# A change to a kernel

A Trainium2 kernel in Tile. Each change is traced through the code before it is run; then its result is given, and at the end why.

## The inputs

From the reference program:

~~~python
D_MODEL = 2048
BATCH = 1
SEQ = 256
DEPTH = 1
CONV_WIDTH = D_MODEL // 2
CONV_KERNEL = 31
SSM_WIDTH = D_MODEL // 2
SSM_GROUP = 16
SSM_GROUPS = SSM_WIDTH // SSM_GROUP
SSM_STATE = 64
N_BRANCHES = 2
IN_WIDTH = 2 * CONV_WIDTH + SSM_WIDTH + N_BRANCHES * D_MODEL
PEER_HEADS = 8
PEER_KEYS = 128
PEER_EXPERTS = PEER_KEYS * PEER_KEYS
PEER_QDIM = 256
PEER_HALF = PEER_QDIM // 2
PEER_TOPK = 16
PEER_TOKEN_BLOCK = 128
RMS_EPS = 1e-6
LN_EPS = 1e-5
DT_MIN = 1e-3
DT_MAX = 1e-1
DEPTH_2 = 2
CHUNK = 64
N_MIXERS = 2
EPS = 1e-6
A_HEADS = 16
A_HEAD_DIM = 128
A_INNER = A_HEADS * A_HEAD_DIM
CONV_K = 4
B_HEADS = 16
B_HEAD_DIM = 128
B_INNER = B_HEADS * B_HEAD_DIM
LEFT_CHUNKS = 8
BAND = (LEFT_CHUNKS + 1) * CHUNK
REL_CLIP = 256
_drawn_inputs = setup_inputs
def setup_inputs(seed=0):
    out = dict(first_inputs(seed))
    for name, value in second_inputs(seed + 1).items():
        if name != "x":
            out[name + "_2"] = value
    return out
def setup_inputs(seed=0):
    import zlib
    import numpy as np
    out = dict(_drawn_inputs(seed))
    spreads = {}
    factors = {'b_gate': 6.134,
     'conv_ln_b': 4.147,
     'ssm_a_re': 8.0,
     'ssm_b_re': 2.775,
     'ssm_b_im': 2.827,
     'ssm_c_re': 2.778,
     'ssm_c_im': 2.892,
     'norm_w_2': 3.129,
     'a_out_norm_w_2': 5.368,
     'b_q_norm_w_2': 8.0,
     'b_k_norm_w_2': 8.0}
    for name, (base, spread) in spreads.items():
        noise = np.random.default_rng([zlib.crc32(name.encode()), seed]).standard_normal(out[name].shape)
        drawn = base * np.exp(spread * noise) if base else spread * noise
        out[name] = __import__('jax').numpy.asarray(drawn.astype(out[name].dtype))
    for name, factor in factors.items():
        out[name] = (out[name] * factor).astype(out[name].dtype)
    return out
~~~

## The kernel

This version passes the check below. Parts that the changes do not touch are left out, as marked.

~~~python
import math
from contextlib import ExitStack
import numpy as np
import concourse.bass as bass
import concourse.tile as tile
from concourse import mybir
from concourse.masks import make_identity
F32 = mybir.dt.float32
F32R = mybir.dt.float32r
I32 = mybir.dt.int32
U32 = mybir.dt.uint32
F16 = mybir.dt.float16
# ... lines 13 to 16 left out
PSUM = bass.MemoryType.PSUM
DRAM = bass.MemoryType.DRAM
P = 128
# ... lines 20 to 44 left out
VEC = {}
# ... lines 46 to 68 left out
        for _ in range(n):
# ... lines 70 to 89 left out
    def tile(self, shape, dt, name):
        return self.pool.tile(shape, dt, name=name, tag="e")
class K:
    def __init__(self, ctx, tc, I, O, stop=None):
        self.ctx, self.tc, self.nc, self.I, self.O = ctx, tc, tc.nc, I, O
# ... lines 95 to 112 left out
        self.ident = c.tile([P, P], F32, name="ident")
# ... lines 114 to 132 left out
                self.marks["V"] = nc.vector.tensor_tensor(out=wl[:, e], in0=raw[:, e], in1=wh[:, e].bitcast(F32), op=ALU.subtract)
# ... lines 134 to 160 left out
        for _ in self.gemm_steps(pf, pieces, x):
# ... lines 162 to 169 left out
    def rsqrt(self, pool, v, shape, name, out=None):
# ... lines 171 to 185 left out
        ps = self.ips.tile([P, 512], F32, name="ts", tag="i")[:, :T].rearrange("p (a n) -> p a n", a=2)
# ... lines 187 to 192 left out
    def token_rsqrt(self, pool, ps, scale, eps, name, out=None):
# ... lines 194 to 201 left out
        ps = self.ips.tile([P, 512], F32, name="sp", tag="i")[:, :T]
        nc.tensor.matmul(ps, lhsT=self.ones, rhs=dg.rearrange("p a n -> p (a n)"), start=True, stop=True)
# ... lines 204 to 207 left out
        V = self.nc.vector
        V.tensor_scalar(out=f, in0=x, scalar1=-87.0, scalar2=88.0, op0=ALU.max, op1=ALU.min)
        V.tensor_scalar(out=n, in0=f, scalar1=1.0 / math.log(2.0), scalar2=MAGIC, op0=ALU.mult, op1=ALU.add)
        V.tensor_scalar(out=n, in0=n, scalar1=-MAGIC, scalar2=None, op0=ALU.add)
        hi = 0.693359375
        V.scalar_tensor_tensor(out=f, in0=n, scalar=-hi, in1=f, op0=ALU.mult, op1=ALU.add)
        V.scalar_tensor_tensor(out=f, in0=n, scalar=hi - math.log(2.0), in1=f, op0=ALU.mult, op1=ALU.add)
        V.tensor_scalar(out=p, in0=f, scalar1=1.0 / 5040, scalar2=None, op0=ALU.mult)
        for c in (1.0 / 720, 1.0 / 120, 1.0 / 24, 1.0 / 6, 0.5, 1.0):
            V.scalar_tensor_tensor(out=p, in0=p, scalar=c, in1=f, op0=ALU.add, op1=ALU.mult)
        V.tensor_scalar(out=n.bitcast(I32), in0=n, scalar1=127.0, scalar2=2.0**23, op0=ALU.add, op1=ALU.mult)
        V.scalar_tensor_tensor(out=out, in0=p, scalar=1.0, in1=n, op0=ALU.add, op1=ALU.mult)
    def first(self):
        tc = self.tc
        self.width = W1
        with ExitStack() as ctx:
            E = ctx.enter_context
# ... lines 225 to 243 left out
    def half_tile(self, name):
        t = self.half.tile([P, 4096], F32, name=name, tag="H")
# ... lines 246 to 248 left out
    def mixers(self):
        nc, tc, I = self.nc, self.tc, self.I
        with ExitStack() as ctx:
            E = ctx.enter_context
# ... lines 253 to 258 left out
            bt = self.big_tile("bt")
            x0 = bt[:, :4096].rearrange("p (k t) -> p k t", k=KT)
# ... lines 261 to 284 left out
            def scale():
# ... lines 286 to 291 left out
                for _ in range(3):
# ... lines 293 to 295 left out
                for _ in range(8):
# ... lines 297 to 301 left out
            xs = scale()
            p1 = block(17, xs)
            p2 = block(18, xs)
            for _ in xs:
# ... lines 306 to 321 left out
            for j in range(8):
# ... lines 323 to 328 left out
                nc.scalar.activation(g, g, AF.Tanh, scale=0.5)
# ... lines 330 to 340 left out
            ob, _ = VEC["bgate"]
            hb = c1.tile([P, 32], F32, name="hb")
            nc.gpsimd.tensor_scalar(out=hb, in0=self.vecs[:, ob : ob + 32], scalar1=0.5, scalar2=None, op0=ALU.mult)
            for j in range(32):
# ... lines 345 to 347 left out
                nc.scalar.activation(gt[:, j, :], g, AF.Tanh, scale=0.5, bias=hb[:, j : j + 1])
# ... lines 349 to 360 left out
            d0, _ = VEC["ssmd"]
# ... lines 362 to 366 left out
            for j in range(8):
                nc.scalar.copy(zh[:, j, :], y[:, j, :])
                nc.vector.tensor_tensor(out=zl[:, j, :], in0=y[:, j, :], in1=zh[:, j, :].bitcast(F32), op=ALU.subtract)
# ... lines 370 to 372 left out
            for j in range(16):
# ... lines 374 to 376 left out
                nc.scalar.activation(tg, pg, AF.Tanh, scale=0.5)
# ... lines 378 to 381 left out
                nc.scalar.copy(mh[:, j, :], m)
                nc.vector.tensor_tensor(out=ml[:, j, :], in0=m, in1=mh[:, j, :].bitcast(F32), op=ALU.subtract)
# ... lines 384 to 403 left out
    def split(self, x, g, xh, xl):
        nc = self.nc
        nc.scalar.activation(xh, x, AF.Copy, scale=g)
        nc.vector.scalar_tensor_tensor(out=xl, in0=x, scalar=g, in1=xh.bitcast(F32), op0=ALU.mult, op1=ALU.subtract)
# ... lines 408 to 415 left out
    def ssm_params(self, c1, cc, sp):
        nc, I = self.nc, self.I
        G = 32
# ... lines 419 to 423 left out
        par = tl(3 * G).rearrange("p (k g) -> p k g", k=3)
        nc.sync.dma_start(par, I["ssm_par"])
        cm = tl(2 * G * 16).rearrange("p (k g h) -> p k g h", k=2, g=G)
        nc.sync.dma_start(cm, I["ssm_c"])
        are, aim, ldt = par[:, 0, :], par[:, 1, :], par[:, 2, :]
        V = nc.vector
        dt = tl(G)
        self.exp(dt, ldt, tl(G), tl(G), tl(G))
        zr = tl(G)
        V.tensor_tensor(out=zr, in0=are, in1=dt, op=ALU.mult)
        r = c1.tile([P, G], F32, name="ssm_r")
        self.exp(r, zr, tl(G), tl(G), tl(G))
        f = tl(G)
        V.tensor_tensor(out=f, in0=aim, in1=dt, op=ALU.mult)
        V.tensor_scalar(out=f, in0=f, scalar1=1.0 / (2.0 * math.pi), scalar2=None, op0=ALU.mult)
        k = tl(G)
        V.tensor_scalar(out=k, in0=f, scalar1=MAGIC, scalar2=-MAGIC, op0=ALU.add, op1=ALU.add)
        f2 = c1.tile([P, G], F32, name="ssm_f")
        V.tensor_tensor(out=f2, in0=f, in1=k, op=ALU.subtract)
# ... lines 443 to 446 left out
        nc.gpsimd.memset(self.hpi, math.pi / 2)
        si, co, ab = tl(G), tl(G), tl(G)
        V.scalar_tensor_tensor(out=ab, in0=f, scalar=-1.0, in1=f, op0=ALU.mult, op1=ALU.max)
        nc.scalar.activation(si, f, AF.Sin, scale=TWO_PI)
        nc.scalar.activation(co, ab, AF.Sin, scale=-TWO_PI, bias=self.hpi)
        nr, ni = tl(G), tl(G)
        V.tensor_tensor(out=nr, in0=r, in1=co, op=ALU.mult)
        V.tensor_scalar(out=nr, in0=nr, scalar1=-1.0, scalar2=None, op0=ALU.add)
        V.tensor_tensor(out=ni, in0=r, in1=si, op=ALU.mult)
        den, t0 = tl(G), tl(G)
        V.tensor_tensor(out=den, in0=are, in1=are, op=ALU.mult)
        V.tensor_tensor(out=t0, in0=aim, in1=aim, op=ALU.mult)
        V.tensor_tensor(out=den, in0=den, in1=t0, op=ALU.add)
        V.reciprocal(out=den, in_=den)
        kr, ki = tl(G), tl(G)
        V.tensor_tensor(out=kr, in0=nr, in1=are, op=ALU.mult)
        V.tensor_tensor(out=t0, in0=ni, in1=aim, op=ALU.mult)
        V.tensor_tensor(out=kr, in0=kr, in1=t0, op=ALU.add)
        V.tensor_tensor(out=kr, in0=kr, in1=den, op=ALU.mult)
        V.tensor_tensor(out=ki, in0=ni, in1=are, op=ALU.mult)
        V.tensor_tensor(out=t0, in0=nr, in1=aim, op=ALU.mult)
        V.tensor_tensor(out=ki, in0=ki, in1=t0, op=ALU.subtract)
        V.tensor_tensor(out=ki, in0=ki, in1=den, op=ALU.mult)
        a1 = tl(G * 16).rearrange("p (g h) -> p g h", g=G)
        a2 = tl(G * 16).rearrange("p (g h) -> p g h", g=G)
        krb = kr.unsqueeze(2).to_broadcast([P, G, 16])
        kib = ki.unsqueeze(2).to_broadcast([P, G, 16])
        nc.gpsimd.memset(cc, 0.0)
        V.tensor_tensor(out=a1, in0=cm[:, 0], in1=krb, op=ALU.mult)
        V.tensor_tensor(out=a2, in0=cm[:, 1], in1=kib, op=ALU.mult)
        for h in range(2):
            s = slice(64 * h, 64 * h + 64)
            d = slice(16 * h, 16 * h + 16)
            V.tensor_tensor(out=cc[s, :, 0, d], in0=a1[s], in1=a2[s], op=ALU.subtract)
        V.tensor_tensor(out=a1, in0=cm[:, 0], in1=kib, op=ALU.mult)
        V.tensor_tensor(out=a2, in0=cm[:, 1], in1=krb, op=ALU.mult)
        for h in range(2):
            s = slice(64 * h, 64 * h + 64)
            d = slice(16 * h, 16 * h + 16)
            V.scalar_tensor_tensor(out=cc[s, :, 1, d], in0=a1[s], scalar=-1.0, in1=a2[s], op0=ALU.mult, op1=ALU.subtract)
        return r, f2
    def ssm_scan(self, c1, prm, u, y, cc, wk, bms, wb, wc):
        nc, I = self.nc, self.I
        V = nc.vector
# ... lines 491 to 499 left out
        def tables(g):
            x, t = xs[g % 4], tabs[g % 4]
            nc.scalar.activation(t[:, 0, :], it, AF.Identity, scale=f[:, g : g + 1], bias=self.magic)
            nc.scalar.activation(t[:, 0, :], t[:, 0, :], AF.Identity, scale=-1.0, bias=self.magic)
# ... lines 504 to 506 left out
            nc.scalar.activation(t[:, 1, :], x, AF.Sin, scale=TWO_PI)
            nc.scalar.activation(x, x, AF.Abs)
            self.last_sin = nc.scalar.activation(t[:, 0, :], x, AF.Sin, scale=-TWO_PI, bias=self.hpi)
            yield
        def scan(g):
# ... lines 512 to 516 left out
            cos = t[:, 0:1, :].to_broadcast([P, 2, T])
            sin = t[:, 1:2, :].to_broadcast([P, 2, T])
# ... lines 519 to 528 left out
            V.tensor_tensor(out=t1[:, 1, :], in0=t1[:, 1, :], in1=t2[:, 0, :], op=ALU.subtract)
            yield
            rb = r[:, g : g + 1].to_broadcast([P, T])
# ... lines 532 to 538 left out
            nc.gpsimd.tensor_tensor(out=t1[:, 0, :], in0=t1[:, 0, :], in1=t2[:, 1, :], op=ALU.subtract)
            nc.gpsimd.tensor_tensor(out=t1[:, 1, :], in0=t1[:, 1, :], in1=t2[:, 0, :], op=ALU.add)
            yield
        def outp(g, yp):
            for n in range(2):
                for i in range(2):
                    r0 = 32 * ((g + i) % 4)
                    nc.tensor.matmul(yp[r0 : r0 + 32, :], lhsT=cc[:, g + i, n, :], rhs=t1s[(g + i) % 5][:, n, :], start=n == 0, stop=n == 1, tile_position=(0, r0))
# ... lines 547 to 571 left out
        V = nc.vector
# ... lines 573 to 580 left out
    def conv_norm(self, sm, cy, ch, cl):
        nc = self.nc
        V = nc.vector
# ... lines 584 to 587 left out
        nc.scalar.activation(ms, mu, AF.Copy, scale=1.0 / 1024)
        yield
        def squares():
            for j in range(8):
                V.tensor_tensor(out=cy[:, j, :], in0=cy[:, j, :], in1=ms, op=ALU.subtract)
# ... lines 593 to 598 left out
        for j in range(8):
            V.tensor_tensor(out=cy[:, j, :], in0=cy[:, j, :], in1=rs, op=ALU.mult)
            nc.scalar.activation(cy[:, j, :], cy[:, j, :], AF.Silu, scale=self.vec("lng", j), bias=self.vec("lnb", j))
            nc.scalar.copy(ch[:, j, :], cy[:, j, :])
            V.tensor_tensor(out=cl[:, j, :], in0=cy[:, j, :], in1=ch[:, j, :].bitcast(F32), op=ALU.subtract)
        yield
    def conv_pe(self, c1, dg, glu, cy, dw, js):
# ... lines 606 to 608 left out
        nc.scalar.copy(dh, dw[:, n:, :])
        dl = c1.tile([P, len(js), 31], F32, name="dwl")
        nc.vector.tensor_tensor(out=dl, in0=dw[:, n:, :], in1=dh.bitcast(F32), op=ALU.subtract)
# ... lines 612 to 617 left out
        for j in js:
            g = dg.tile([P, 2, 30 + T], F32R, name="g", bufs=1)
            nc.scalar.copy(g[:, 0], glu[:, j, :])
            nc.vector.tensor_tensor(out=g[:, 1], in0=glu[:, j, :], in1=g[:, 0].bitcast(F32), op=ALU.subtract)
            yield
            ps = self.ips.tile([P, 512], F32, name="cps", tag="i")
            for k in range(31):
                d = [dg.tile([P, P], F32R, name="d%d" % i) for i in range(2)]
                nc.scalar.activation(d[0], self.ident, AF.Copy, scale=dh.bitcast(F32)[:, j - n, k : k + 1])
                nc.scalar.activation(d[1], self.ident, AF.Copy, scale=dl[:, j - n, k : k + 1])
# ... lines 628 to 636 left out
    def experts_in(self):
        nc, tc, I = self.nc, self.tc, self.I
        V = nc.vector
        with ExitStack() as ctx:
            E = ctx.enter_context
            self.ips = E(tc.tile_pool(name="ip2", bufs=1, space=PSUM))
# ... lines 643 to 653 left out
            bt = self.big_tile("btk")
# ... lines 655 to 658 left out
            tk = self.topk(sc, bt, ijg, iota)
            def score(k, q):
# ... lines 661 to 663 left out
                nc.scalar.copy(sc[:, :, k, :], pq)
# ... lines 665 to 704 left out
    def topk(self, sc, bt, ijg, iota):
        nc = self.nc
        V = nc.vector
        off = [0]
        def area(n):
            a = bt[:, off[0] : off[0] + n]
# ... lines 711 to 716 left out
        rep = [[area(P) for _ in range(2)] for _ in range(2)]
        cand = [area(256) for _ in range(2)]
        crep = [area(256) for _ in range(2)]
        LOW = -3.0e38
        def head(e):
# ... lines 722 to 725 left out
            for h in range(2):
                for c in range(2):
                    V.max_index(out=idx[:, h, e, c, 0:8], in_max=top[:, h, e, c, 0:8], in_values=sc[:, h, 2 * e + c, :])
                    V.match_replace(out=rep[h][c], in_to_replace=top[:, h, e, c, 0:8], in_values=sc[:, h, 2 * e + c, :], imm_value=LOW)
            yield
            for h in range(2):
                for c in range(2):
                    V.max(out=top[:, h, e, c, 8:16], in_=rep[h][c])
            yield
            for h in range(2):
                for c in range(2):
                    V.max_index(out=idx[:, h, e, c, 8:16], in_max=top[:, h, e, c, 8:16], in_values=rep[h][c])
            yield
            for h in range(2):
                a = top[:, h, e, 0, :].unsqueeze(2).to_broadcast([P, 16, 16])
                b = top[:, h, e, 1, :].unsqueeze(1).to_broadcast([P, 16, 16])
# ... lines 742 to 755 left out
        def last():
# ... lines 757 to 771 left out
            V.tensor_tensor(out=ex, in0=bb, in1=bb[:, :, 0:1].to_broadcast([P, 16, 16]), op=ALU.subtract)
            nc.scalar.activation(ex, ex, AF.Exp)
# ... lines 774 to 776 left out
            V.tensor_tensor(out=ex, in0=ex, in1=su.unsqueeze(2).to_broadcast([P, 16, 16]), op=ALU.mult)
            yield
            eqs = [area(1024).rearrange("p (e k a) -> p e k a", e=4, k=16) for _ in range(2)]
            ij = area(512).rearrange("p (c h e k) -> p c h e k", c=2, h=2, e=8)
            it = iota[:, 0:16].unsqueeze(1).unsqueeze(1).to_broadcast([P, 4, 16, 16])
            for c, sel in ((0, af), (1, bf)):
                for h in range(2):
                    s = sel[:, h * P : h * P + P].rearrange("p (e k) -> p e k", e=8)
                    for x in range(2):
                        e = slice(4 * x, 4 * x + 4)
                        V.tensor_tensor(out=eqs[x], in0=s[:, e, :].unsqueeze(3).to_broadcast([P, 4, 16, 16]), in1=it, op=ALU.is_equal)
                        yield
                    for x in range(2):
                        e = slice(4 * x, 4 * x + 4)
                        V.tensor_tensor(out=eqs[x], in0=eqs[x], in1=xf[:, h, e, c, :].unsqueeze(2).to_broadcast([P, 4, 16, 16]), op=ALU.mult)
# ... lines 792 to 796 left out
            for h in range(2):
                for k, src in enumerate((ij[:, 0, h, :], ij[:, 1, h, :], ex.rearrange("p g k -> p (g k)")[:, h * P : h * P + P])):
                    pt = self.ips.tile([P, 512], F32, name="pt", tag="i")[:, :P]
                    nc.tensor.transpose(pt, src, self.ident)
                    nc.scalar.copy(ijg[:, k, h * P : h * P + P], pt)
# ... lines 802 to 806 left out
            nc.scalar.copy(half, g)
            V.tensor_tensor(out=l, in0=g, in1=half, op=ALU.subtract)
            nc.scalar.copy(h, half)
            yield
        return lambda e: head(e) if e < 8 else last()
    def gates(self, wps, ijg, iota, w):
        nc = self.nc
        V = nc.vector
        late = []
        ps = None
        for t in range(T + GLAG):
# ... lines 818 to 826 left out
            if z >= 0 and z % GB == GB - 1:
# ... lines 828 to 833 left out
                if z % 8 == 7:
                    yield
                    self.gate_block(ps.rearrange("p t j -> p j t"), w, slice(z - 7, z + 1))
                    self.gated = z + 1
    def gate_block(self, pj, w, s):
        nc = self.nc
        for k, (a, n) in enumerate(((0, 32), (32, 32), (64, 32), (96, 16), (112, 16))):
# ... lines 841 to 844 left out
            if m < n:
                nc.scalar.copy(w[k][:, m:, s], pj[:, a + m : a + n, :])
    def experts_out(self):
        nc, tc, I = self.nc, self.tc, self.I
        V = nc.vector
        with ExitStack() as ctx:
            E = ctx.enter_context
# ... lines 852 to 857 left out
            def finish(acc, g):
                y = [yp.tile([P, 512], F32, name=f"y{a}") for a in range(2)]
                for a in range(2):
                    nc.scalar.copy(y[a], acc[a])
                yield
                for j in (0, 2):
# ... lines 864 to 866 left out
                    for i in range(2):
                        for a in range(2):
                            nc.tensor.transpose(pt[:, i, a, :], y[a][:, (j + i) * P : (j + i + 1) * P], self.ident)
# ... lines 870 to 872 left out
            for g0, ng in ((0, 3), (3, 1)):
                acc = [[(vps if g0 == 0 else vps2).tile([P, 512], F32, name="va", tag="v") for _ in range(2)] for _ in range(ng)]
                for c in range(0, P, 2):
                    parts = []
                    for e in range(2):
# ... lines 878 to 880 left out
                        with tc.high_priority(None):
                            nc.scalar.copy(ah, a)
                            V.tensor_tensor(out=al, in0=a, in1=ah.bitcast(F32), op=ALU.subtract)
# ... lines 884 to 897 left out
    def take_x2(self, sm, x, j0):
# ... lines 899 to 902 left out
        xg = [sm.tile([P, T], F32, name="xg") for _ in range(2)]
        for i in range(2):
# ... lines 905 to 907 left out
            nc.scalar.activation(xg[i], x[:, i, :], AF.Copy, scale=self.vec("fin", j))
# ... lines 909 to 917 left out
    def ip2(self):
        return self.ip()[:, :T].rearrange("p (k n) -> p k n", k=2)
    def second(self):
        tc = self.tc
        with ExitStack() as ctx:
            E = ctx.enter_context
            self.wide = E(tc.tile_pool(name="wide", bufs=1))
# ... lines 925 to 937 left out
    def delta(self, ctx):
        nc, tc, I = self.nc, self.tc, self.I
        V, S = nc.vector, nc.scalar
        E = ctx.enter_context
# ... lines 942 to 945 left out
        hq = E(tc.tile_pool(name="dhq", bufs=8))
# ... lines 947 to 949 left out
        def tmp(name, shape=(P, 2, P)):
            return sm.tile(list(shape), F32, name=name)
        tab = self.wide.tile([P, 8192], F32, name="tab", tag="W")
        mk = tab[:, 7168:7464]
        nc.gpsimd.dma_start(mk, I["dmask"])
        i16 = tab[0:64, 6912:7168]
# ... lines 956 to 960 left out
        H = 16
        pab = self.gps_tile()[:64]
        def heads_in():
            k = 0
            raw = self.fetch(I["a_ab"])
            for o in range(0, 1024, T):
                wh, wl = (sm.tile([P, T], F32R, name=n) for n in ("wh", "wl"))
                S.copy(wh, raw[:, o : o + T])
                V.tensor_tensor(out=wl, in0=raw[:, o : o + T], in1=wh.bitcast(F32), op=ALU.subtract)
                for i in range(0, T, 64):
                    s = slice(i, i + 64)
# ... lines 972 to 976 left out
        for g, n in ((ga, 12), (g0, 12), (ga, 5), (g0, 5)):
            for _ in range(n):
                next(g, None)
        ab = tmp("ab", (64, T))
        S.copy(ab, self.fold(pab))
# ... lines 982 to 984 left out
        r1T = self.token_rsqrt(c, p1, 1.0 / 2048, 1e-6, "n1")
        v2 = c.tile([P, 2], F32, name="v2")
        V.tensor_tensor(out=v2, in0=r1T, in1=r1T, op=ALU.mult)
        V.scalar_tensor_tensor(out=v2, in0=p2[:, :, 0], scalar=1.0 / 2048, in1=v2, op0=ALU.mult, op1=ALU.mult)
        V.tensor_scalar(out=v2, in0=v2, scalar1=1e-6, scalar2=None, op0=ALU.add)
        y = self.rsqrt(c, v2, [P, 2], "n2")
        rrT = c.tile([P, 2], F32, name="rrT")
        V.tensor_tensor(out=rrT, in0=r1T, in1=y, op=ALU.mult)
# ... lines 993 to 1010 stand in the diff
            with tc.high_priority(None):
                V.tensor_tensor(out=xb, in0=pt[:, :, 32 : 32 + H], in1=rT, op=ALU.mult)
                S.activation(xb, xb, AF.Tanh, scale=0.5)
                V.tensor_tensor(out=x, in0=pt[:, :, 0:H], in1=rT, op=ALU.mult)
                V.tensor_tensor(out=x, in0=x, in1=mk[:, 280:296].unsqueeze(1).to_broadcast([P, 2, H]), op=ALU.add)
                V.tensor_scalar(out=bT.rearrange("p h a -> p a h"), in0=xb, scalar1=0.5, scalar2=0.5, op0=ALU.mult, op1=ALU.add)
                V.scalar_tensor_tensor(out=e, in0=x, scalar=-1.0, in1=x, op0=ALU.mult, op1=ALU.min)
                S.activation(e, e, AF.Exp)
# ... lines 1019 to 1028 left out
                S.activation(ea[:, 0, :], mk[:, 264:280], AF.Exp)
                V.scalar_tensor_tensor(out=x, in0=x, scalar=-1.0, in1=ea[:, 0:1, :].to_broadcast([P, 2, H]), op0=ALU.mult, op1=ALU.mult)
            for _ in range(WAIT[0]):
                yield
            tri = mk[:, 136:264]
            pg, pr = self.ip2(), self.ip2()
            for a in range(2):
                nc.tensor.matmul(pr[:H, a, :], lhsT=x[:, a, :], rhs=tri, start=True, stop=True)
            gr = tmp("gr", (H, T))
            S.copy(gr, pr[:H].rearrange("p a n -> p (a n)"))
            for a in range(2):
                nc.tensor.matmul(pg[:, a, :H], lhsT=tri, rhs=x[:, a, :], start=True, stop=True)
            V.tensor_copy(gT.rearrange("p h a -> p a h"), pg[:, :, 0:H])
            nc.gpsimd.dma_start(gd, gr)
# ... lines 1043 to 1056 stand in the diff
                    S.activation(et[:, s], et[:, s], AF.Exp)
                if h == 3:
                    S.activation(egl, r4[:, :, :, 63], AF.Exp)
                    for q in range(2):
                        s = slice(64 * q, 64 * q + 64)
# ... lines 1062 to 1080 stand in the diff
            self.spread(sm, rrT, rr)
            taps(p0[:, :T], 16, out, True)
            yield
        pre = Side()
        def conv(blk, out, early, works):
            ps = self.gemm([w_in[blk, 0], w_in[blk, 1]], xa, self.mix(*works))
            taps(ps, blk, out, early)
        def taps(ps, blk, out, early):
            w = ch[:, blk // H, blk % H] if early else cw[:, blk]
# ... lines 1090 to 1093 left out
            S.activation(y, ci[:, 0:T], AF.Copy, scale=w[:, 0:1])
# ... lines 1095 to 1101 left out
        def stage(h, k, v):
            q = hd[h]["q"]
            b = h % 4
            bt = bts[h // 4 % 2]
            pk = self.ip2()
            for a in range(2):
                nc.tensor.transpose(pk[:, a, :], k[:, a * P : a * P + P], self.ident)
            junk = tmp("junk")
            for a in range(2):
                S.activation(junk[:, a, :], pk[:, a, :], AF.Square, accum_out=st["ksq"][:, h, a : a + 1])
            na, pa, ks = st["na"][:, h, :], st["pa"][:, h, :], st["ksq"][:, h, :]
            V.tensor_scalar(out=ks, in0=ks, scalar1=1e-6, scalar2=None, op0=ALU.add)
# ... lines 1114 to 1136 stand in the diff
            for a in range(2):
                nc.tensor.transpose(pv[:, a, :], v[:, a * P : a * P + P], self.ident)
            vb = hq.tile([P, 2, P], F32, name="vb")
            S.copy(vb, pv)
            for a in range(2):
                nc.tensor.transpose(pq[:, a, :], q[:, a * P : a * P + P], self.ident)
            for a in range(2):
                S.activation(junk[:, a, :], pq[:, a, :], AF.Square, accum_out=st["qsq"][:, h, a : a + 1])
            hd[h].update(kd=kd, kb=kb, kq=kq, vb=vb)
            yield
# ... lines 1147 to 1154 stand in the diff
            ki = c.tile([P, 8], F32, name="ki%d" % (b % 2))
            V.tensor_copy(ki, st["ksq"][:, hs, :].rearrange("p h a -> p (h a)"))
            rk = self.rsqrt(c, ki, [P, 8], "rk")
            yield
            V.tensor_tensor(out=ki, in0=ki, in1=rk, op=ALU.mult)
            for h in range(4):
                vb = hd[4 * b + h]["vb"]
                for a in range(2):
                    V.tensor_scalar(out=vb[:, a, :], in0=vb[:, a, :], scalar1=ki[:, 2 * h + a : 2 * h + a + 1], scalar2=None, op0=ALU.mult)
# ... lines 1164 to 1166 left out
            for s in range(15):
                n, m = 15 - s, s + 1
                w = tt[:, : n * m].rearrange("p (n m) -> p n m", m=m)
                nc.gpsimd.tensor_tensor(out=w, in0=bb[:, s, s + 1 :].unsqueeze(2).to_broadcast([64, n, m]),
                                in1=xs[:, s : s + 1, :m].to_broadcast([64, n, m]), op=ALU.mult)
                d = xs[:, s + 1 :, :m]
                nc.gpsimd.tensor_tensor(out=d, in0=d, in1=w, op=ALU.add)
                if s % 3 == 2:
                    yield
            nc.gpsimd.tensor_copy(xv, xs.rearrange("m r s -> m s r"))
# ... lines 1177 to 1190 stand in the diff
            b = h % 4
            N = bts[h // 4 % 2][:, b]
# ... lines 1193 to 1213 stand in the diff
            pu = mm2(Y, D["vb"])
# ... lines 1215 to 1221 stand in the diff
            st_ = tmp("S", (P, P))
            ot = tmp("ot")
            pq = self.ip2()
            for n in range(4):
                a, q = n // 2, n % 2
                s = slice(64 * q, 64 * q + 64)
                cs = slice(64 * n, 64 * n + 64)
                if n:
                    pw = self.ip()[:, :P]
                    nc.tensor.matmul(pw[s], lhsT=wt[:, cs], rhs=st_, start=True, stop=True, tile_position=(0, 64 * q))
                    V.scalar_tensor_tensor(out=vv[s, a, :], in0=pw[s], scalar=st["na"][s, h, a : a + 1], in1=vv[s, a, :], op0=ALU.mult, op1=ALU.add)
                    nc.tensor.matmul(pq[s, a, :], lhsT=D["q"][:, cs], rhs=st_, start=True, stop=True, tile_position=(0, 64 * q))
# ... lines 1234 to 1247 stand in the diff
                yield
            junk = tmp("junk2")
            for a in range(2):
                S.activation(junk[:, a, :], ot[:, a, :], AF.Square, accum_out=st["osq"][:, h, a : a + 1])
            D["ot"] = ot
            yield
        def finish(b):
            hs = slice(4 * b, 4 * b + 4)
# ... lines 1256 to 1263 left out
            for h in range(4 * b, 4 * b + 4):
                ot = hd[h]["ot"]
                for a in range(2):
                    S.activation(ot[:, a, :], ot[:, a, :], AF.Copy, scale=ro[:, h % 4, a : a + 1])
                po = self.ip2()
                for a in range(2):
                    nc.tensor.transpose(po[:, a, :], ot[:, a, :], self.ident)
                S.activation(od[0][:, h, :], po.rearrange("p a n -> p (a n)"), AF.Copy, scale=self.vec("ao"))
# ... lines 1272 to 1274 left out
        for h in range(H):
# ... lines 1276 to 1279 left out
            hd[h]["q"] = hq.tile([P, T], F32, name="q")
# ... lines 1281 to 1299 left out
        def split(h):
            if not pair:
                while "inverse" not in hd[12]:
                    side.step()
                xo = self.wide.tile([P, 8192], F32, name="xo", tag="W")
# ... lines 1305 to 1307 left out
            S.copy(hl[:, 0], o)
            V.tensor_tensor(out=hl[:, 1], in0=o, in1=hl[:, 0].bitcast(F32), op=ALU.subtract)
        for h in range(H):
            ps = self.gemm([w_in[48 + h, 0], w_in[48 + h, 1]], xa, self.mix((side, ZSTEP / 16, "")))
            z = tmp("z", (P, T))
# ... lines 1313 to 1320 left out
        for h in range(H - LAG, H):
# ... lines 1322 to 1324 left out
    def delta_out(self, ctx):
        nc, tc, I = self.nc, self.tc, self.I
        V = nc.vector
# ... lines 1328 to 1333 left out
        for j in range(16):
            if j % 2 == 0:
                xr = xp.tile([P, 2, T], F32, name="xr")
                nc.sync.dma_start(xr, self.x2d[:, j : j + 2, :])
                V.tensor_tensor(out=xr, in0=xr, in1=self.r1.unsqueeze(1).to_broadcast([P, 2, T]), op=ALU.mult)
# ... lines 1339 to 1344 left out
    def attention(self, ctx):
        nc, tc, I = self.nc, self.tc, self.I
        V, S = nc.vector, nc.scalar
        E = ctx.enter_context
# ... lines 1349 to 1358 left out
        def tmp(name, shape=(P, 2, P)):
            return sm.tile(list(shape), F32, name=name)
# ... lines 1361 to 1363 left out
        V.scalar_tensor_tensor(out=r2, in0=rT, scalar=1.0 / P, in1=rT, op0=ALU.mult, op1=ALU.mult)
        wqk = c.tile([P, 1], F32, name="wqk")
        V.tensor_scalar(out=wqk, in0=self.vec("bq"), scalar1=self.vec("bk"), scalar2=float(P) ** -0.5, op0=ALU.mult, op1=ALU.mult)
        att = self.att = c.tile([P, 16, T], F32, name="att")
        done = set()
        def head(h, q, k, vT, bias):
            sq = hs.tile([P, 2, 2], F32, name="sq")
            junk = tmp("junk")
# ... lines 1372 to 1374 left out
            pq = self.ip2()
            for a in range(2):
                nc.tensor.transpose(pq[:, a, :], q[:, a, :], self.ident)
            q = tmp("q", (P, T))
            V.tensor_copy(q, pq.rearrange("p a n -> p (a n)"))
            yield
            V.tensor_tensor(out=sq, in0=sq, in1=r2.unsqueeze(1).to_broadcast([P, 2, 2]), op=ALU.mult)
# ... lines 1382 to 1384 left out
            V.tensor_tensor(out=rn, in0=rn, in1=rT.unsqueeze(1).to_broadcast([P, 2, 2]), op=ALU.mult)
            yield
            kT = tmp("kT")
            for a in range(2):
                S.activation(kT[:, a, :], k[:, a, :], AF.Copy, scale=rn[:, 0, a : a + 1])
            pb = self.ip2()
            for a in range(2):
                nc.tensor.transpose(pb[:, a, :], kT[:, a, :], self.ident)
            kh = tmp("kh", (P, T))
            S.activation(kh, pb.rearrange("p a n -> p (a n)"), AF.Copy, scale=wqk)
# ... lines 1395 to 1403 left out
            for a, sl in enumerate((slice(0, P), slice(P, 384))):
                V.tensor_reduce(out=mx[:, a : a + 1], in_=s[:, sl], axis=AX.X, op=ALU.max)
            V.tensor_scalar(out=mx, in0=mx, scalar1=-1.0, scalar2=None, op0=ALU.mult)
            for a, sl in enumerate((slice(0, P), slice(P, 384))):
                S.activation(s[:, sl], s[:, sl], AF.Exp, bias=mx[:, a : a + 1], accum_out=su[:, a : a + 1])
            yield
            V.reciprocal(out=su, in_=su)
            for a, sl in enumerate((slice(0, P), slice(P, 384))):
# ... lines 1412 to 1414 left out
            for i in range(3):
                nc.tensor.transpose(pp[:, i * P : i * P + P], s[:, i * P : i * P + P], self.ident)
            pT = sp.tile([P, 384], F32, name="pT")
            S.copy(pT, pp)
# ... lines 1419 to 1422 left out
            S.copy(att[:, h, :], po)
            done.add(h)
            yield
        sides = [Side() for _ in range(NQ)]
        works = [(x, BSTEP / 16, "") for x in sides]
        def product(i, out, scale):
            ps = [self.gps.tile([P, 512], F32, name="g", tag="g") for _ in range(2)]
            between = self.mix(*works)
            k = 0
            for piece in range(8):
                for wh, wl in self.strips(I["b_w_t"][i, piece]):
                    for a in range(2):
                        s = slice(a * P, a * P + P)
                        nc.tensor.matmul(ps[a], lhsT=xh[:, k, s], rhs=wh, start=k == 0, stop=False)
                        nc.tensor.matmul(ps[a], lhsT=xl[:, k, s], rhs=wh, start=False, stop=False)
                        self.marks["P"] = nc.tensor.matmul(ps[a], lhsT=xh[:, k, s], rhs=wl, start=False, stop=k == KT - 1)
# ... lines 1439 to 1441 left out
            for a in range(2):
                if scale:
                    S.activation(out[:, a, :], ps[a], AF.Copy, scale=rT[:, a : a + 1])
                else:
                    S.copy(out[:, a, :], ps[a])
        for g in range(4):
# ... lines 1448 to 1454 left out
            for h in heads:
                bias = bp.tile([P, T], F32, name="bias")
                nc.gpsimd.dma_start(bias, I["b_bias"][h])
                nc.gpsimd.memset(bias[0:64, 192:256], -1.0e30)
                s = slice(h % 4 * P, h % 4 * P + P)
                sides[h % NQ].add(head(h, q[:, :, s], k[:, :, s], v[:, :, s], bias))
        self.spread(sm, rT, rb)
        xo = self.wide.tile([P, 8192], F32, name="xo2", tag="W")
        self.ox = self.pair(xo, KT)
        for h in range(16):
            ps = self.gemm([w_in[h, 0], w_in[h, 1]], xb, self.mix(*works))
            z = tmp("z", (P, T))
            V.tensor_tensor(out=z, in0=ps, in1=rb, op=ALU.mult)
            t = tmp("zt", (P, T))
            S.activation(t, z, AF.Tanh, scale=0.5)
# ... lines 1470 to 1474 left out
            S.copy(self.ox.h[:, h, :], z)
            V.tensor_tensor(out=self.ox.l[:, h, :], in0=z, in1=self.ox.h[:, h, :].bitcast(F32), op=ALU.subtract)
    def attention_out(self, ctx):
        nc, tc, I = self.nc, self.tc, self.I
# ... lines 1479 to 1493 left out
def body(tc, I, O, stop=None):
# ... lines 1495 to 1499 left out
def lay(inputs):
    g = {n: np.asarray(a) for n, a in inputs.items()}
# ... lines 1502 to 1504 left out
    def wt(w):
        k, n = w.shape
        return np.ascontiguousarray(w.reshape(k // 1024, 8, P, n // P, P).transpose(3, 0, 2, 1, 4)).reshape(n // P, k // 1024, P, 1024)
    A["xT"] = np.ascontiguousarray(g["x"][0].T.reshape(KT, P, T).transpose(1, 0, 2))
    A["vecs"] = np.ascontiguousarray(np.concatenate([
# ... lines 1510 to 1513 left out
    A["w_in"] = wt(g["w_in"][0])
    A["conv_w"] = np.ascontiguousarray(g["conv_w_dw"][0].reshape(31, 8, P).transpose(2, 1, 0))
    A["conv_w_out"] = wt(g["conv_w_out"][0])
    A["ssm_w_val"] = wt(g["ssm_w_val"][0])
    A["ssm_w_gate"] = wt(g["ssm_w_gate"][0])
    A["w_out"] = wt(g["w_out"][0])
    A["peer_w_q"] = wt(g["peer_w_q"][0])
    A["sub_keys"] = np.ascontiguousarray(g["peer_sub_keys"][0].reshape(16, P, P).transpose(2, 0, 1))
    A["peer_u"] = np.ascontiguousarray(g["peer_u"][0].reshape(P, P, 2, 8, P).transpose(1, 2, 4, 3, 0)).reshape(P, 2, P, 1024)
    A["peer_v"] = np.ascontiguousarray(g["peer_v"][0].reshape(P, 64, 2, 4, 512).transpose(1, 3, 0, 2, 4)).reshape(64, 4, P, 1024)
    def gp(v):
        return v.reshape(32, 2, 64).transpose(1, 2, 0).reshape(P, 32)
    ldt = np.broadcast_to(g["ssm_log_dt"][0][:, None], (64, 64))
    A["ssm_par"] = np.ascontiguousarray(np.stack([gp(g["ssm_a_re"][0]), gp(g["ssm_a_im"][0]), gp(ldt)], axis=1))
    A["ssm_c"] = np.ascontiguousarray(np.stack([
        g[n][0].reshape(32, 2, 16, 64).transpose(1, 3, 0, 2).reshape(P, 32, 16) for n in ("ssm_c_re", "ssm_c_im")], axis=1))
    b = np.zeros((8, P, 4, 2, P), g["ssm_b_re"].dtype)
# ... lines 1531 to 1538 left out
    A["a_w_in"] = wt(aw[:, :8192])
    ab = np.zeros((2048, 64), aw.dtype)
    ab[:, 0:16] = aw[:, 8192:8208]
    ab[:, 32:48] = aw[:, 8208:8224]
    A["a_ab"] = np.ascontiguousarray(ab.reshape(KT, P, 64).transpose(1, 0, 2)).reshape(P, 1024)
    A["a_conv"] = np.ascontiguousarray(g["a_conv_w_2"][0].reshape(4, 48, P).transpose(2, 1, 0))
    A["a_w_out"] = wt(g["a_w_out_2"][0])
    bw = g["b_w_in_2"][0]
    A["b_w_in"] = wt(bw[:, 6144:])
    A["b_w_t"] = np.ascontiguousarray(bw[:, :6144].reshape(8, 2, P, 12, 512).transpose(3, 0, 2, 1, 4)).reshape(12, 8, P, 1024)
    A["b_w_out"] = wt(g["b_w_out_2"][0])
    rel = 384 + np.arange(P)[:, None] - np.arange(T)[None, :]
# ... lines 1551 to 1558 stand in the diff
    A["dmask"] = m
    A["i16"] = np.ascontiguousarray(np.broadcast_to(np.eye(16, dtype=np.float32).reshape(1, 256), (64, 256)))
    return A
def kernel(**inputs):
    import concourse.bacc as _bacc
    from concourse.bass_utils import run_bass_kernel_spmd as _run
    A = lay(inputs)
    nc = _bacc.Bacc("TRN2", target_bir_lowering=False, num_devices=1)
    I = {n: nc.dram_tensor(n, list(a.shape), mybir.dt.from_np(a.dtype), kind="ExternalInput").ap() for n, a in A.items()}
# ... lines 1568 to 1571 left out
    out = np.asarray(r.results[0]["out"])
    return np.ascontiguousarray(out.transpose(2, 1, 0).reshape(1, T, KT * P))
~~~

## The check

Each version is built for the chip and then run in the instruction-level simulator with its race detector on. The run must end, and the outputs must be finite and agree with the reference within bounds. A version can fail by a data race, a semaphore race, a deadlock, NaN or inf, wrong values, a read of memory that it has not written, or a refusal by the build. The simulator fills memory that was never written with NaN and refuses most reads of bytes that still belong to an earlier tile. Tile gives a tile its slot at its first write; tiles of one tag take their slots in the order in which the code first writes them, while other ready work may be reordered; a deadlock over slots is found when the kernel is built.

## Change 1, to the kernel above

~~~diff
--- before.py
+++ after.py
@@ -993,18 +993,18 @@
         def small(name, w=2):
             return c.tile([P, H, w], F32, name=name)
         gT, bT, egc, glT = small("gT"), small("bT"), small("egc"), small("glT")
-        egl, ekd = small("egl", 4), c.tile([P, 4, H], F32, name="ekd")
+        egl, ekd = small("egl", 4), c.tile([P, 2, H], F32, name="ekd")
         pt = self.ip2()[:, :, :64]
         for a in range(2):
             nc.tensor.transpose(pt[:, a, :], ab[:, a * P : a * P + P], self.ident[:64, :64])
         xw = tab[:, 6400:6912].rearrange("p (k a h) -> p k a h", k=16, a=2)
         x, e, n, f, p, ea, xb = (xw[:, i] for i in range(7))
         rT = rrT.unsqueeze(2).to_broadcast([P, 2, H])
-        et = tab[:, 0:4096].rearrange("p (h a n) -> p h a n", h=H, a=2)
-        bts = [c.tile([P, 4, 2, P], F32, name="bt%d" % i) for i in range(2)]
-        xx = c.tile([P, 2, 4, 2, P], F32, name="xx")
+        et = tab[:, 0:2048].rearrange("p (h a n) -> p h a n", h=H, a=2)
+        bts = [c.tile([P, 4, 2, 64], F32, name="bt%d" % i) for i in range(2)]
+        xx = c.tile([P, 2, 4, 2, 64], F32, name="xx")
         xd, xt = xx[:, 0], xx[:, 1]
-        xx = xx.rearrange("p k h a (u s) -> p (k h a) u s", u=8)
+        xx = xx.rearrange("p k h a (u s) -> p (k h a) u s", u=4)
         gd = self.dram.tile([H, T], F32, name="gd")
         rep = self.keep.tile([P, 16, T], F32, name="rep", tag="o")
         def decay():
@@ -1043,14 +1043,14 @@
             nc.gpsimd.dma_start(rep, gd.unsqueeze(0).to_broadcast([P, H, T]))
             self.spread(sm, r1T, r1)
             S.activation(egc, gT, AF.Exp)
-            nc.gpsimd.memset(ekd, 0.0)
             for _ in range(WAIT[1]):
                 yield
             r4 = rep.rearrange("p h (n c) -> p h n c", c=64)
             for h in range(H):
                 for a in range(2):
-                    s = slice(a * P, a * P + P)
-                    V.scalar_tensor_tensor(out=et[:, h, a, :], in0=rep[:, h, s], scalar=gT[:, h, a : a + 1], in1=mk[:, 0:P], op0=ALU.subtract, op1=ALU.add)
+                    for q in range(2):
+                        s = slice(64 * q, 64 * q + 64)
+                        V.scalar_tensor_tensor(out=et[s, h, a, :], in0=r4[s, h, 2 * a + q, :], scalar=gT[s, h, a : a + 1], in1=mk[s, 0:64], op0=ALU.subtract, op1=ALU.add)
                 yield
                 if h % 4 == 3:
                     s = slice(h - 3, h + 1)
@@ -1062,19 +1062,22 @@
                         V.tensor_copy(glT[s], r4[s, :, q::2, 63])
                         V.tensor_tensor(out=glT[s], in0=glT[s], in1=gT[s], op=ALU.subtract)
                         for a in range(2):
-                            S.activation(ekd[s, 2 * a + q, :], glT[s, :, a], AF.Exp)
+                            S.activation(ekd[s, a, :], glT[s, :, a], AF.Exp)
                     yield
         st = {n: small(n) for n in ("ksq", "qsq", "osq", "na", "pa")}
         bd = self.dram.tile([64, 16, 16], F32, name="bd")
         xdr = self.dram.tile([2, 64, T], F32, name="xdr")
-        ext = tab[:, 4096:5120].rearrange("p (m u s) -> p m u s", m=8, u=8)
+        ext = tab[:, 4096:4608].rearrange("p (m u s) -> p m u s", m=8, u=4)
         cmp = tab[:, 5120:5376].rearrange("p (m s) -> p m s", m=16)
         xs, xv, bb, tt = (tab[0:64, o : o + 256].rearrange("p (r s) -> p r s", r=16) for o in (5376, 5632, 5888, 6144))
         tt = tt.rearrange("m r s -> m (r s)")
-        bmask = mk[:, P:136].unsqueeze(1).unsqueeze(3)
+        bmask = mk[:, P : P + 4].unsqueeze(1).unsqueeze(3)
         hd = [{} for _ in range(H)]
         od = []
-        mid = self.ident.unsqueeze(1).to_broadcast([P, 2, P])
+        i64 = c.tile([P, 64], F32, name="i64")
+        nc.gpsimd.tensor_tensor(out=i64, in0=self.ident[:, :64], in1=self.ident[:, 64:], op=ALU.add)
+        mid = i64.unsqueeze(1).to_broadcast([P, 2, 64])
+        chunks = [(q, slice(64 * q, 64 * q + 64)) for q in range(2)]
         def start(out):
             for _ in range(WAIT[2]):
                 yield
@@ -1114,23 +1117,23 @@
             V.reciprocal(out=na, in_=ks)
             V.tensor_tensor(out=pa, in0=na, in1=bT[:, h, :], op=ALU.mult)
             V.tensor_scalar(out=na, in0=pa, scalar1=-1.0, scalar2=None, op0=ALU.mult)
-            kd = hq.tile([P, 4, P], F32, name="kd")
+            kd = hq.tile([P, 2, P], F32, name="kd")
             kb = hq.tile([P, 2, P], F32, name="kb")
-            for n in range(4):
-                S.activation(kd[:, n, :], pk[:, n // 2, :], AF.Copy, scale=ekd[:, n, h : h + 1])
-            for a in range(2):
+            for a in range(2):
+                S.activation(kd[:, a, :], pk[:, a, :], AF.Copy, scale=ekd[:, a, h : h + 1])
                 S.activation(kb[:, a, :], pk[:, a, :], AF.Copy, scale=egc[:, h, a : a + 1])
             yield
-            pkk, pkq = self.ip2(), self.ip2()
-            for a in range(2):
-                s = slice(a * P, a * P + P)
-                nc.tensor.matmul(pkk[:, a, :], lhsT=k[:, s], rhs=k[:, s], start=True, stop=True)
+            pkk, pkq = self.ip2()[:, :, :64], self.ip2()[:, :, :64]
+            def inside(ps, x):
+                for a in range(2):
+                    for n, s in chunks:
+                        t = slice(a * P + 64 * n, a * P + 64 * n + 64)
+                        nc.tensor.matmul(ps[s, a, :], lhsT=k[:, t], rhs=x[:, t], start=True, stop=True, tile_position=(0, 64 * n))
+            inside(pkk, k)
             for a in range(2):
                 V.scalar_tensor_tensor(out=bt[:, b, a, :], in0=pkk[:, a, :], scalar=na[:, a : a + 1], in1=et[:, h, a, :], op0=ALU.mult, op1=ALU.mult)
-            for a in range(2):
-                s = slice(a * P, a * P + P)
-                nc.tensor.matmul(pkq[:, a, :], lhsT=k[:, s], rhs=q[:, s], start=True, stop=True)
-            kq = hq.tile([P, 2, P], F32, name="kq")
+            inside(pkq, q)
+            kq = hq.tile([P, 2, 64], F32, name="kq")
             V.tensor_tensor(out=kq, in0=pkq, in1=et[:, h], op=ALU.mult)
             yield
             pv, pq = self.ip2(), self.ip2()
@@ -1147,8 +1150,8 @@
         def batch(b):
             bt = bts[b % 2]
             hs = slice(4 * b, 4 * b + 4)
-            bv = bt.rearrange("p h a (u s) -> p (h a) u s", u=8)
-            V.tensor_tensor(out=ext, in0=bv, in1=bmask.to_broadcast([P, 8, 8, 16]), op=ALU.mult)
+            bv = bt.rearrange("p h a (u s) -> p (h a) u s", u=4)
+            V.tensor_tensor(out=ext, in0=bv, in1=bmask.to_broadcast([P, 8, 4, 16]), op=ALU.mult)
             V.tensor_reduce(out=cmp[:, 0:8, :], in_=ext.rearrange("p m u s -> p m s u"), axis=AX.X, op=ALU.add)
             nc.gpsimd.dma_start(bd.rearrange("(m q) r s -> (q r) m s", q=8), cmp[:, 0:8, :])
             V.tensor_tensor(out=bv, in0=bv, in1=ext, op=ALU.subtract)
@@ -1177,14 +1180,15 @@
             for k, x in enumerate((xs, xv)):
                 nc.gpsimd.dma_start(xdr[k], x.rearrange("m r s -> m (r s)"))
             nc.gpsimd.dma_start(cmp, xdr.rearrange("k (m q) (r s) -> (q r) (k m) s", q=8, s=16))
-            nc.gpsimd.tensor_tensor(out=xx, in0=cmp.unsqueeze(2).to_broadcast([P, 16, 8, 16]), in1=bmask.to_broadcast([P, 16, 8, 16]), op=ALU.mult)
+            nc.gpsimd.tensor_tensor(out=xx, in0=cmp.unsqueeze(2).to_broadcast([P, 16, 4, 16]), in1=bmask.to_broadcast([P, 16, 4, 16]), op=ALU.mult)
             hd[4 * b]["inverse"] = True
             for _ in range(DELAY if b < 3 else 0):
                 yield
         def mm2(lhsT, rhs):
-            ps = self.ip2()
-            for a in range(2):
-                nc.tensor.matmul(ps[:, a, :], lhsT=lhsT[:, a, :], rhs=rhs[:, a, :], start=True, stop=True)
+            ps = self.ip2()[:, :, : rhs.shape[2]]
+            for a in range(2):
+                for n, s in chunks:
+                    nc.tensor.matmul(ps[s, a, :], lhsT=lhsT[s, a, :], rhs=rhs[s, a, :], start=True, stop=True, tile_position=(64 * n, 64 * n))
             return ps
         def chain(h):
             D = hd[h]
@@ -1193,21 +1197,21 @@
             X, XT = xd[:, b], xt[:, b]
             pm = mm2(X, N)
             pv = mm2(N, X)
-            M, W, U = tmp("M"), tmp("W"), tmp("U")
+            M, W, U = (tmp(n, (P, 2, 64)) for n in "MWU")
             S.copy(M, pm)
             S.copy(W, pv)
             V.tensor_tensor(out=U, in0=pv, in1=mid, op=ALU.add)
             yield
             pg = mm2(M, W)
-            G = tmp("G")
+            G = tmp("G", (P, 2, 64))
             V.tensor_tensor(out=G, in0=pg, in1=mid, op=ALU.add)
             yield
             pz = mm2(G, XT)
-            Z = tmp("Z")
+            Z = tmp("Z", (P, 2, 64))
             S.copy(Z, pz)
             yield
             py = mm2(U, Z)
-            Y = tmp("Y")
+            Y = tmp("Y", (P, 2, 64))
             S.copy(Y, py)
             yield
             vv = tmp("vv")
@@ -1215,7 +1219,10 @@
             for a in range(2):
                 S.activation(vv[:, a, :], pu[:, a, :], AF.Copy, scale=st["pa"][:, h, a : a + 1])
             wt = tmp("wt")
-            pw = mm2(D["kb"], Y)
+            pw = self.ip2()
+            for a in range(2):
+                for n, s in chunks:
+                    nc.tensor.matmul(pw[:, a, s], lhsT=D["kb"][s, a, :], rhs=Y[s, a, :], start=True, stop=True, tile_position=(64 * n, 0))
             S.copy(wt, pw)
             yield
             wt = wt.rearrange("p a n -> p (a n)")
@@ -1234,14 +1241,15 @@
                 yield
                 if n < 3:
                     pS = self.ip()[:, :P]
-                    nc.tensor.matmul(pS, lhsT=D["kd"][:, n, :], rhs=vv[:, a, :], start=True, stop=True)
+                    nc.tensor.matmul(pS, lhsT=D["kd"][s, a, :], rhs=vv[s, a, :], start=True, stop=True, tile_position=(64 * q, 0))
                     if n == 0:
                         S.copy(st_, pS)
                     else:
                         V.scalar_tensor_tensor(out=st_, in0=st_, scalar=egl[:, h, n : n + 1], in1=pS, op0=ALU.mult, op1=ALU.add)
                 if q == 1:
                     pi = self.ip()[:, :P]
-                    nc.tensor.matmul(pi, lhsT=D["kq"][:, a, :], rhs=vv[:, a, :], start=True, stop=True)
+                    for i, t in chunks:
+                        nc.tensor.matmul(pi[t], lhsT=D["kq"][t, a, :], rhs=vv[t, a, :], start=True, stop=True, tile_position=(64 * i, 64 * i))
                     S.copy(ot[:, a, :], pi)
                     s = slice(64, P) if a == 0 else slice(0, P)
                     V.scalar_tensor_tensor(out=ot[s, a, :], in0=pq[s, a, :], scalar=egc[s, h, a : a + 1], in1=ot[s, a, :], op0=ALU.mult, op1=ALU.add)
@@ -1551,8 +1559,8 @@
     A["b_bias"] = np.ascontiguousarray(g["b_rel_bias_2"][0][:, rel])
     i, j = np.arange(P)[:, None], np.arange(P)[None, :]
     m = np.zeros((P, 296), np.float32)
-    m[:, 0:P] = np.where((i // 64 == j // 64) & (j >= i), 0.0, -1e30)
-    m[:, P:136] = i // 16 == j[:, :8]
+    m[:, 0:64] = np.where(j[:, :64] >= i % 64, 0.0, -1e30)
+    m[:, P : P + 4] = i % 64 // 16 == j[:, :4]
     m[:, 136:264] = (i // 64 == j // 64) & (j >= i)
     m[:, 264:280] = g["a_a_log_2"][0]
     m[:, 280:296] = g["a_dt_bias_2"][0]
~~~

### Trace

1. Hunks in order.
- H1: `ekd` [P,4,H] becomes [P,2,H]; `et` shrinks to `tab[:, 0:2048]` (n=64); `bts`, `xx` last dim 64, u=4.
- H2: `memset(ekd)` removed; `et` written per 64-partition half from `r4`, mask `mk[s, 0:64]`.
- H3: `ekd[s, a, :]`; `ext` 512 columns; `bmask` 4 columns; new `i64`, `chunks`; `mid` from `i64`.
- H4: `kd` [P,2,P]; `pkk`, `pkq` 64 columns, column tiles (0, 64n); `kq` [P,2,64].
- H5, H6: `bv`, `ext`, `xx` with u=4.
- H6: `mm2` issues four matmuls at (64n, 64n) into one `ip2()` tile.
- H7: M, W, U, G, Z, Y become [P,2,64].
- H8: `pw` written by four matmuls at (64n, 0) into one `ip2()` tile.
- H9: `pS` one K=64 matmul at (64q, 0); `pi` two at (64i, 64i).
- H10: host masks `m[:, 0:64]`, `m[:, P:P+4]`.

2. H1, H2, `et`. 16·2·64 = 2048 columns, which matches. Partition p = 64q + r in half a is token 128a + 64q + r, chunk 2a+q. For a=1, q=1, `r4[s, h, 3, :]` holds tokens 192..255. The mask is 0 where j >= i % 64, the diagonal block of the old mask. In0, scalar and in1 all use slice `s`, so the SBUF inputs start on the same partition. Both q and both a are written before `Exp` on `et[:, s]`.

3. Removed memset. Is `ekd` read unwritten? The loop over q and a writes `ekd[0:64, a]` and `ekd[64:128, a]` for a = 0, 1, which is the whole tile. The zeros earlier masked `kd` to one chunk. Now `kd[s, a, :]` and `vv[s, a, :]` select the chunk by partition: n=0 gives a=0, rows 0:64; n=1 gives a=0, rows 64:128; n=2 gives a=1, rows 0:64. The sum is the same as before.

4. `i64 = ident[:, :64] + ident[:, 64:]` on GpSimd, all operands in SBUF, each partition read by its own core. Row 5 has its 1 at column 5; row 69 has it at column 69 − 64 = 5. It is written before `chain` reads `mid`.

5. H5, H6, H10. `ext` has 8·4·16 = 512 columns, 4096..4608, below `cmp` at 5120. `bmask[i, u]` is 1 for u = i % 64 // 16. For row 70, old block 4 covered columns 64..79, which is new block 0, columns 0..15. The reduce over u gives the same `cmp`. `xx` as (k h a) = 16, u=4, s=16 fits the broadcast [P,16,4,16]. `tri` at 136:264 is untouched.

6. H4. `pk[:, a, :]` is scaled by `ekd[:, a, h]`, shapes [P,128] and [P,1]. In `inside`, a=0, n=1 gives t = 64:128, lhsT [128,64], output `ps[64:128, 0, :64]`, position (0,64), matching the output's start partition. The four matmuls cover all partitions of both a. The Trainium skill, "PSUM — Partial Sum Buffer", says different column tiles may use one bank at once on disjoint partitions, and a start flag clears bits and not data. Each matmul has `start=True, stop=True`, so the a=1 start leaves the a=0 values readable.

7. `mm2`. For `mm2(X, N)`: n=0 reads partitions 0:64 and writes `ps[0:64, a, :64]`; n=1 reads 64:128 and writes `ps[64:128, a, :64]`. These are different row tiles in one bank. Do they meet in one bank × quadrant? n=0 writes quadrants 0, 1 and n=1 writes quadrants 2, 3. The measured collision on that page is for different row tiles in one bank × quadrant, which is not the case here; the AWS sentence it quotes forbids the shared bank for different row tiles without the quadrant qualifier. This stays a possible conflict. The values hold: the old operands were block diagonal in 64×64 blocks, and each matmul forms one block. `mm2(Y, vb)` gives `ps[:, :, :128]` from lhsT [64,64] and rhs [64,128], fully written. `pi[t]` has the same geometry and the same open question.

8. H8, `pw`. `ip2` returns `self.ip()[:, :T]` viewed as [P,2,128], 256 fp32 = 1 KiB per partition, so both a lie in one 2 KiB bank. The four matmuls:
- a=0, n=0: lhsT `kb[0:64, 0, :]` [64,128], out `pw[:, 0, 0:64]`, tile (0,0).
- a=0, n=1: lhsT `kb[64:128, 0, :]`, out `pw[:, 0, 64:128]`, tile (64,0).
- a=1, n=0: out `pw[:, 1, 0:64]`, tile (0,0).
- a=1, n=1: out `pw[:, 1, 64:128]`, tile (64,0).

M = 128, so every output spans partitions 0..127, all four quadrants. Consecutive matmuls alternate between row tiles 0 and 64 of one tiling mode and write the same bank × quadrants, 64 fp32 columns each.

9. What orders them? The Trainium skill, "TensorE: Matmul & The Clock Gate", says matmuls start and end in program order, but that those on distinct row groups run concurrently, a few ns apart. So program order does not keep these two writes from overlapping. The four calls stand back to back in one loop with no `yield`, no reader between them, and no data dependence, since their columns are disjoint. Tile gives two TensorE instructions queue order only, and a separate PSUM tile per row tile would keep these two row tiles apart; here there is one, `pw = self.ip2()`. The PSUM page reports a collision error for this pairing at four or more columns per matmul. The old `mm2(D["kb"], Y)` used K=128 on the full array, so the hazard is new. No printed line closes it.

10. The values of `pw`, conflict aside: column 64n + j of half a is the sum over chunk rows of kb × Y, as before, and `wt[:, cs]` indexes it unchanged.

11. H9, `pS`. One matmul per fresh `self.ip()` tile, tile row 64q equal to the start partition of `kd[s]` and `vv[s]`. Its neighbours `pw[s]`, `pq[s, a]` and `pi` are other live tiles, and two live tiles do not share a bank. The body of `ip` is left out.

12. Space and slots. Tiles shrink except `i64` (256 B). The number and order of `ip`/`ip2` calls in `stage` and `chain` are unchanged, so no new slot cycle arises.

13. Weighing. Shapes, tile positions, first writes and values trace correctly, so a refusal, an unwritten read or wrong arithmetic is not indicated. The possible conflict of step 7 comes first in `chain(0)` and has the same class. The conflict of steps 8 and 9 is present on every schedule, in every head. The forecast is a PSUM bank conflict between row tiles, reported as a data race, at the latest at the `pw` matmuls of the first `chain`.

Verdict before the run: it fails with a data race (chance of passing: 10 in 100).

### Result

The version failed with a data race.

~~~text
PsumBankConflict: PSUM bank conflict (core 0): PE WRITE(ip_24070) and the earlier PE WRITE(ip_24070) both use PSUM bank 4, partitions 0-31, and nothing orders them: the earlier instruction is PE instruction #13018 and engine PE is only synchronized with PE instructions through #13003. PSUM collision: two Tensor Engine matmuls from different row tiles (stationary operands at SBUF partitions 0 and 64, tiling mode 64x128) write the same PSUM bank quadrant (partitions 0-127 and 0-127) without ordering. The PE array runs different row tiles of one tiling mode concurrently; on trn2 this is NRT error 1004 (PSUM_COLLISION) at 4 or more fp32 columns per matmul and silently wrong sums at 1-2 columns.
Prior Instruction I-24071 :  PE Matmult out=[dt.float32@ip_24070_set:[[512, 128], [1, 64]]] in=[dt.float32@Y_24042_set:[[128, 64], [1, 64]], dt.float32@kb_22887_set:[[256, 64], [1, 128]]] start_tensor_calc=True stop_tensor_calc=True tile_size=(64, 128) tile_position=(0, 0) 
Current Instruction I-24072 :  PE Matmult out=[dt.float32@ip_24070_set+64:[[512, 128], [1, 64]]] in=[dt.float32@Y_24042_set+8192:[[128, 64], [1, 64]], dt.float32@kb_22887_set+16384:[[256, 64], [1, 128]]] start_tensor_calc=True stop_tensor_calc=True tile_size=(64, 128) tile_position=(64, 0) 
~~~

## Trying a fix

Steps 8 and 9 found this: I-24071 at (0, 0) and I-24072 at (64, 0), the `a` = 0 pair reading `kb` and `Y`, write ip_24070 in bank 4 over partitions 0-127. Each row tile needs its own PSUM tile; compact `Y` rules out one full-height matmul.

~~~diff
--- before.py
+++ after.py
@@ -1220,9 +1220,9 @@
                 S.activation(vv[:, a, :], pu[:, a, :], AF.Copy, scale=st["pa"][:, h, a : a + 1])
             wt = tmp("wt")
-            pw = self.ip2()
-            for a in range(2):
-                for n, s in chunks:
+            for n, s in chunks:
+                pw = self.ip2()
+                for a in range(2):
                     nc.tensor.matmul(pw[:, a, s], lhsT=D["kb"][s, a, :], rhs=Y[s, a, :], start=True, stop=True, tile_position=(64 * n, 0))
-            S.copy(wt, pw)
+                S.copy(wt[:, :, s], pw[:, :, s])
             yield
             wt = wt.rearrange("p a n -> p (a n)")
~~~

Each `pw` tile now receives matmuls from one row tile only, and each copy reads just the columns written there, so `wt` is complete. The earlier `mm2` calls, in disjoint quadrants, ran without a report, and `pi` has their geometry. The new risk is one more `ip2` tile per head; `chain` already holds `pm` and `pv` together, so a slot deadlock is unlikely. The `pS` matmuls have not yet been reached and could hide a fault. Chance of passing: 87 in 100.

The patched version passed the check.

The pass confirms that one `pw` tile per row tile removes the conflict, and that the extra `ip2` tile brings no slot deadlock; the patched version was not run on a chip. The patch cures the fault: matmuls of the two row tiles may still overlap, in separate tiles. That each `self.ip2()` call makes a PSUM tile of its own rests on the left-out body of `ip`; the pass agrees with it. The patch gives up the single copy, since `wt` is now filled by two. The pass also covers `pS`, `mm2` and `pi`, which need no mending for the checker.

## Why change 1 failed

The deciding rule stands in the message and in the Trainium skill, "PSUM — Partial Sum Buffer": writes from different row tiles of one tiling mode into one bank × quadrant without ordering collide, disjoint columns or not. The earlier `mm2(D["kb"], Y)` contracted over all 128 partitions, one row tile, where queue order suffices. A chip would be harmed (not run): these matmuls write 64 fp32 columns each, above the 4 from which the page reports error 1004.

The trace in hindsight. The forecast was right, and steps 8 and 9 decided it.

The doubt of step 7 is settled for the checker: `mm2` runs before `pw` in `chain` without a report, and the patched version keeps `mm2` and `pi[t]` unchanged, their row tiles writing different quadrants. On the chip that case is not run, and the AWS sentence without the quadrant qualifier stays open. Step 8 took the view's size from the printed `ip2`, but that the view lies inside one bank rests on the left-out body of `ip`; the message confirms it for the `a` = 0 pair, with a row step of 512 fp32 and bank 4 for both writes. What step 12 says of slots is borne out as far as a deadlock goes: one would have been found when change 1 was built, before the run that reported the race.

To carry over. When a full-array matmul is split into row tiles with `tile_position`, list for each matmul its PSUM tile and the partitions it writes. Where only queue order stands between them, row tiles of one tiling mode that write the same quadrants need separate PSUM banks, even with disjoint columns.
